# A change to a kernel

A Trainium2 kernel in Tile. Each change is traced through the code before it is run; then its result is given, and at the end why.

## The inputs

From the reference program:

~~~python
D_MODEL = 1024
BATCH = 1
SEQ = 1024
DEPTH = 2
PLE_DIM = 256
SB_HEADS = 8
SB_HEAD_DIM = 64
SB_WIDTH = SB_HEADS * SB_HEAD_DIM
RW_HEADS = 8
RW_HEAD_DIM = 64
RW_WIDTH = RW_HEADS * RW_HEAD_DIM
RW_DECAY_LORA = 64
RW_AAA_LORA = 64
RW_GATE_LORA = 160
RW_GN_EPS = 64e-5
RW_IN = 3 * RW_WIDTH + RW_DECAY_LORA + RW_AAA_LORA + RW_GATE_LORA
HYB_IN = 3 * SB_WIDTH + RW_IN
HYB_OUT = SB_WIDTH + RW_WIDTH
MLA_HEADS = 16
MLA_NOPE = 64
MLA_ROPE = 32
MLA_V = 64
MLA_Q_RANK = 384
MLA_KV_RANK = 256
MLA_DOWN = MLA_Q_RANK + MLA_KV_RANK + MLA_ROPE
ROPE_THETA = 10000.0
FFN_DIM = 2816
CONV_WIDTH = 3
Q_BLOCK = 128
NORM_EPS = 1e-6
N_EVEN = (DEPTH + 1) // 2
N_ODD = DEPTH // 2
kernel_name = "hybrid_sb_rwkv7_mla_convglu"
F32 = jnp.float32
~~~

The reference program's inputs, by name, type and shape:

~~~text
x: float32 [1, 1024, 1024]
p: float32 [2, 1, 1024, 256]
positions: int32 [1, 1024]
attn_norm: float32 [2, 1024]
ffn_norm: float32 [2, 1024]
ffn_w_in: float32 [2, 1024, 5632]
ffn_conv_w: float32 [2, 3, 2816]
ffn_conv_b: float32 [2, 2816]
ffn_w_out: float32 [2, 2816, 1024]
ple_w_proj: float32 [2, 256, 1024]
ple_norm: float32 [2, 1024]
ple_gate_norm: float32 [2, 1024]
ple_w_gate: float32 [2, 1024, 1024]
hyb_w_in: float32 [1, 1024, 3360]
hyb_w_out: float32 [1, 1024, 1024]
rw_mu: float32 [1, 1824]
rw_w0: float32 [1, 512]
rw_w2: float32 [1, 64, 512]
rw_a0: float32 [1, 512]
rw_a2: float32 [1, 64, 512]
rw_g2: float32 [1, 160, 512]
rw_k_k: float32 [1, 512]
rw_k_a: float32 [1, 512]
rw_r_k: float32 [1, 8, 64]
rw_ln_w: float32 [1, 512]
rw_ln_b: float32 [1, 512]
mla_w_down: float32 [1, 1024, 672]
mla_q_norm: float32 [1, 384]
mla_kv_norm: float32 [1, 256]
mla_w_uq: float32 [1, 384, 1536]
mla_w_ukv: float32 [1, 256, 2048]
mla_w_o: float32 [1, 1024, 1024]
final_norm: float32 [1024]
~~~

## The kernel

This version passes the check below. Parts that the changes do not touch are left out, as marked.

~~~python
from contextlib import ExitStack
import numpy as np
import concourse.bacc as bacc
import concourse.bass as bass
import concourse.tile as tile
from concourse import mybir
from concourse.bass_utils import run_bass_kernel_spmd
from concourse.masks import make_identity
F32 = mybir.dt.float32
R = mybir.dt.float32r
I32 = mybir.dt.int32
BF = mybir.dt.bfloat16
AF = mybir.ActivationFunctionType
OP = mybir.AluOpType
AX = mybir.AxisListType
PSUM = bass.MemoryType.PSUM
P = 128
S = 1024
D = 1024
KD = D // P
BW = 512
NBLK = S // BW
FFN = 2816
NFT = FFN // P
NORM_EPS = 1e-6
GN_EPS = 64e-5
HEADS = 8
# ... lines 28 to 34 stand in the diff
MLA_H = 16
QR = 384
KVR = 256
ROPE_HALF = 16
MLA_SCALE = 1.0 / float(np.sqrt(96.0))
COLS = {}
def _col_layout():
    at = 0
    for name, n in (
        ("attn_norm0", 8), ("attn_norm1", 8), ("ffn_norm0", 8), ("ffn_norm1", 8),
        ("ple_norm0", 8), ("ple_norm1", 8), ("ple_gate_norm0", 8), ("ple_gate_norm1", 8),
        ("final_norm", 8),
# ... lines 47 to 57 left out
class Trunk:
    def __init__(self, ctx, tc, t):
        self.ctx, self.tc, self.nc, self.t = ctx, tc, tc.nc, t
    def constants(self):
        nc, tc = self.nc, self.tc
        cp = self.ctx.enter_context(tc.tile_pool(reuse_waits="tile", name="const", bufs=1))
# ... lines 64 to 74 left out
        self.causal, self.before = [cp.tile([P, P], BF, name=n) for n in ("causal", "before")]
# ... lines 76 to 81 left out
    def sumsq_step(self, pool, acc, src, first):
        nc = self.nc
        if first:
            nc.scalar.activation(out=acc, in_=src, func=AF.Square)
        else:
            sq = pool.tile([P, BW], F32, name="sq", bufs=2)
            nc.scalar.activation(out=sq, in_=src, func=AF.Square)
            nc.vector.tensor_tensor(out=acc, in0=acc, in1=sq, op=OP.add)
    def rms_from(self, pool, psum, acc, n, out):
        nc = self.nc
        ps = psum.tile([P, BW], F32, name="mm")
        nc.tensor.matmul(ps, lhsT=self.ones, rhs=acc, start=True, stop=True)
# ... lines 94 to 96 left out
    def root(self, pool, psum, acc, n, tag="sd", bufs=2):
        nc, g = self.nc, BW // P
        ps = psum.tile([P, BW], F32, name="mm")
        for i in range(g):
            nc.tensor.matmul(ps[:, i:i + 1], lhsT=acc[:, i * P:(i + 1) * P], rhs=self.ones[:, 0:1], start=True, stop=True)
# ... lines 102 to 108 left out
    def spread(self, psum, diag):
        r = psum.tile([P, BW], F32, name="mm")
        self.nc.tensor.matmul(r, lhsT=self.ones, rhs=diag, start=True, stop=True)
        return r
    def split(self, hi, lo, src, eng=None):
        nc = self.nc
        nc.scalar.copy(out=hi, in_=src)
        (eng or nc.gpsimd).tensor_tensor(out=lo, in0=src, in1=hi, op=OP.subtract)
    def split_scaled(self, hi, lo, src, g):
        nc = self.nc
        nc.scalar.activation(out=hi, in_=src, func=AF.Copy, scale=g)
        nc.vector.scalar_tensor_tensor(out=lo, in0=src, scalar=g, in1=hi, op0=OP.mult, op1=OP.subtract)
    def weights(self, wp, src, kt, m, tag="", rawbufs=None, bufs=None):
        nc = self.nc
        raw = wp.tile([P, kt, m], F32, name="wraw" + tag, bufs=rawbufs or self.wbufs[0])
        nc.sync.dma_start(out=raw, in_=src)
        bufs = bufs or self.wbufs[1]
        hi = wp.tile([P, kt, m], R, name="whi" + tag, bufs=bufs)
        lo = wp.tile([P, kt, m], R, name="wlo" + tag, bufs=bufs)
        self.split(hi, lo, raw)
        return hi, lo
    def mm3(self, ps, terms, first=True, last=True, part=None):
        nc = self.nc
        seq = []
        for (wh, wl), (xh, xl) in terms:
            seq += [[(wh, xh), (wh, xl), (wl, xh)], [(wh, xh), (wl, xh)], [(wh, xl)]][0 if part is None else 1 + part]
        for i, (w, x) in enumerate(seq):
            nc.tensor.matmul(ps, lhsT=w, rhs=x, start=first and i == 0, stop=last and i == len(seq) - 1)
    def fetch(self, wp, job, bufs=None):
        src, kt, m, evac = job
        kp = min(kt, 4)
        return [(k, kp, self.weights(wp, src[:, k:k + kp], kp, m, rawbufs=bufs, bufs=bufs)) for k in range(0, kt, kp)]
    def linears(self, wp, pm, xs, jobs, major=False, before=None, between=None, ws=None, lo_last=False):
        ws = ws or [self.fetch(wp, job) for job in jobs]
        blocks = [[b] for b in range(NBLK)] if major or len(jobs) > 1 else [range(NBLK)]
        for bl in blocks:
            psums = [{} for job in jobs]
            parts = (0, 1) if lo_last and bl[0] < lo_last else (None,)
            for part in parts:
                for n, ((src, kt, m, evac), pieces) in enumerate(zip(jobs, ws)):
# ... lines 149 to 151 left out
                    for b in bl:
                        if part != 1:
                            ps[b] = pm.tile([P, BW], F32, name="mm")
                    for i, (k0, kp, (wh, wl)) in enumerate(pieces):
                        for b in bl:
                            xh, xl = xs[b]
                            self.mm3(ps[b][:m], [((wh[:, k], wl[:, k]), (xh[:, k0 + k], xl[:, k0 + k])) for k in range(kp)],
                                     first=i == 0 and part != 1, last=i == len(pieces) - 1 and part != 0, part=part)
            for b in bl:
                if before:
                    before(b)
                for (src, kt, m, evac), ps in zip(jobs, psums):
                    evac(b, ps[b])
    def operand(self, pool):
        return [(pool.tile([P, KD, BW], R, name="xh", bufs=NBLK), pool.tile([P, KD, BW], R, name="xl", bufs=NBLK))
                for b in range(NBLK)]
    def norm_split(self, pool, psum, h, xs, gname, row):
        accs, rb = [], []
        for b, (xh, xl) in enumerate(xs):
            bs = slice(b * BW, (b + 1) * BW)
            for k in range(KD):
                self.split_scaled(xh[:, k], xl[:, k], h[:, k, bs], self.col(gname, k))
        for b in range(NBLK):
            bs = slice(b * BW, (b + 1) * BW)
            acc = row.tile([P, BW], F32, name="row")
            for k in range(KD):
                self.sumsq_step(pool, acc, h[:, k, bs], k == 0)
            accs.append(acc)
        def rms(b):
            rb.append(row.tile([P, BW], F32, name="row"))
            self.rms_from(pool, psum, accs[b], D, rb[b])
        return rb, rms
# ... lines 184 to 194 stand in the diff
        nc, t = self.nc, self.t
        def job(f):
            def ev(b, ps):
                bs = slice(b * BW, (b + 1) * BW)
                nc.vector.tensor_tensor(out=h[:, f, bs], in0=h[:, f, bs], in1=ps, op=OP.add)
            return t[name][f], KD, P, ev
        jobs = [job(f) for f in range(KD)]
        ws = [self.fetch(self.wp, j) for j in jobs[:3]]
        xs = self.operand(self.xp)
        for b, (xh, xl) in enumerate(xs):
            for k in range(KD):
                self.split(xh[:, k], xl[:, k], o[k][b], eng=nc.vector)
        load_h(h)
        self.in_groups(xs, jobs, ws=ws, lo_last=True)
    def in_groups(self, xs, jobs, head=3, tail=3, before=None, last=(None, None), ws=None, lo_last=False):
        n = len(jobs)
        cuts = [0, head] + list(range(head + 1, n - tail + 1)) + [n]
        for a, b in zip(cuts, cuts[1:]):
            if a < b:
                at_end = last if b == n else (None, None)
                self.linears(self.wp, self.pm, xs, jobs[a:b], before=at_end[0] if a else before, between=at_end[1],
                             ws=None if a else ws, lo_last=lo_last and a == 0)
    def conv_glu(self, h, layer):
        nc, t = self.nc, self.t
        wp, sp, pm = self.wp, self.sp, self.pm
        w_in, w_out = t["ffn_w_in"], t["ffn_w_out"]
        xs = self.operand(self.xp)
        rb, rms = self.norm_split(sp, pm, h, xs, f"ffn_norm{layer}", self.row)
        group = 2
        def gate_up(i):
            gt = sp.tile([P, 2 + S], F32, name="gt")
            nc.vector.memset(gt[:, 0:2], 0.0)
            mh = [self.block_tile(0, R) for b in range(NBLK)]
            ml = [self.block_tile(1, R) for b in range(NBLK)]
            def gate(b, ps):
                nc.vector.tensor_tensor(out=gt[:, 2 + b * BW:2 + (b + 1) * BW], in0=ps, in1=rb[b], op=OP.mult)
            def up(b, ps):
# ... lines 232 to 235 left out
                nc.scalar.activation(out=c0, in_=gt[:, o + 2:o + 2 + BW], func=AF.Identity,
                                     scale=self.col(f"conv_w{layer}2", i), bias=self.col(f"conv_b{layer}", i))
                nc.vector.scalar_tensor_tensor(out=c0, in0=gt[:, o + 1:o + 1 + BW], scalar=self.col(f"conv_w{layer}1", i),
                                               in1=c0, op0=OP.mult, op1=OP.add)
                nc.vector.scalar_tensor_tensor(out=c0, in0=gt[:, o:o + BW], scalar=self.col(f"conv_w{layer}0", i),
# ... lines 241 to 243 left out
                self.split(mh[b], ml[b], u)
            return (w_in[layer, NFT + i], KD, P, gate), (w_in[layer, i], KD, P, up), (mh, ml)
        for c in range(NFT // group):
            todo, ms = [], []
            for i in range(c * group, (c + 1) * group):
                g, u, m = gate_up(i)
                todo += [g, u]
                ms.append(m)
            if c == 0:
                self.linears(wp, pm, xs, todo[:3], before=rms)
                todo = todo[3:]
            for job in todo:
                self.linears(wp, pm, xs, [job])
            ws = []
            for i in range(c * group, (c + 1) * group):
                src = w_out[layer, i * P:(i + 1) * P, :].rearrange("p (f m) -> p f m", m=P)
                ws.append([self.weights(wp, src[:, f:f + 4], 4, P) for f in (0, 4)])
            for b in range(NBLK):
                bs = slice(b * BW, (b + 1) * BW)
                for f in range(KD):
                    ps = pm.tile([P, BW], F32, name="mm")
# ... lines 265 to 294 stand in the diff
        sp, pm = self.sp, self.pm
        e = [[self.block_tile(b) for b in range(NBLK)] for f in range(KD)]
        eacc = [self.row.tile([P, BW], F32, name="row") for b in range(NBLK)]
        for b in range(NBLK):
            bs = slice(b * BW, (b + 1) * BW)
            nc.sync.dma_start(out=eacc[b], in_=self.ed[layer][:, KD, bs])
            for f in range(KD):
                nc.sync.dma_start(out=e[f][b], in_=self.ed[layer][:, f, bs])
        xs = self.operand(self.xp)
        rb, rms = self.norm_split(sp, pm, h, xs, f"ple_gate_norm{layer}", self.row)
        eb = []
        def before(b):
            rms(b)
            eb.append(self.row.tile([P, BW], F32, name="row"))
            self.rms_from(sp, pm, eacc[b], D, eb[b])
        def job(f):
            def ev(b, ps):
# ... lines 312 to 315 left out
                nc.vector.scalar_tensor_tensor(out=e[f][b], in0=e[f][b], scalar=self.col(f"ple_norm{layer}", f),
# ... lines 317 to 319 left out
            return t["ple_w_gate"][layer, f], KD, P, ev
        self.in_groups(xs, [job(f) for f in range(KD)], before=before, last=last)
    def ple_old(self, h, layer, last=(None, None)):
        nc, t = self.nc, self.t
        wp, sp, pm = self.wp, self.sp, self.pm
        ph = [sp.tile([P, S], R, name="ph", tag="gt") for k in range(2)]
        pl = [[sp.tile([P, BW], R, name="pl", tag=("u", "c0")[k]) for b in range(NBLK)] for k in range(2)]
        for b in range(NBLK):
            bs = slice(b * BW, (b + 1) * BW)
            for k in range(2):
                praw = wp.tile([P, BW], F32, name="praw", tag="wraw", bufs=self.wbufs[0])
                nc.sync.dma_start(out=praw, in_=t["p"][layer, :, k, bs])
                self.split(ph[k][:, bs], pl[k][b], praw)
        e = [[self.block_tile(b) for b in range(NBLK)] for f in range(KD)]
        eacc = [self.row.tile([P, BW], F32, name="row") for b in range(NBLK)]
        for f in range(KD):
            wh, wl = self.weights(wp, t["ple_w_proj"][layer, f], 2, P)
            for b in range(NBLK):
                bs = slice(b * BW, (b + 1) * BW)
                ps = pm.tile([P, BW], F32, name="mm")
                self.mm3(ps, [((wh[:, k], wl[:, k]), (ph[k][:, bs], pl[k][b])) for k in range(2)])
                nc.scalar.copy(out=e[f][b], in_=ps)
                self.sumsq_step(sp, eacc[b], e[f][b], f == 0)
        xs = self.operand(self.xp)
        rb, rms = self.norm_split(sp, pm, h, xs, f"ple_gate_norm{layer}", self.row)
        eb = []
        def before(b):
            rms(b)
            eb.append(self.row.tile([P, BW], F32, name="row"))
            self.rms_from(sp, pm, eacc[b], D, eb[b])
        def job(f):
            def ev(b, ps):
# ... lines 352 to 355 left out
                nc.vector.scalar_tensor_tensor(out=e[f][b], in0=e[f][b], scalar=self.col(f"ple_norm{layer}", f),
# ... lines 357 to 359 left out
            return t["ple_w_gate"][layer, f], KD, P, ev
        self.in_groups(xs, [job(f) for f in range(KD)], before=before, last=last)
    def final(self, out):
        nc, sp, pm = self.nc, self.sp, self.pm
        acc, scaled, diag = {}, {}, {}
        def sums(h, b):
            bs = slice(b * BW, (b + 1) * BW)
            acc[b], scaled[b] = sp.tile([P, BW], F32, name="facc", tag="c0"), []
            for k in range(KD):
                self.sumsq_step(sp, acc[b], h[:, k, bs], k == 0)
                scaled[b].append(self.block_tile(b))
                nc.scalar.activation(out=scaled[b][k], in_=h[:, k, bs], func=AF.Copy, scale=self.col("final_norm", k))
        def root(b):
            diag[b] = self.root(sp, pm, acc[b], D)
        def scale(b, pool=()):
            r = self.spread(pm, diag[b])
            if pool:
                rs = self.wp.tile([P, BW], F32, name="rs", tag="wraw", bufs=self.wbufs[0])
# ... lines 378 to 385 left out
    def rope_tables(self, sp, cosb, sinb, ssgn):
# ... lines 387 to 390 left out
        for bits in (7, 9, 11):
            step = 2.0 ** (np.floor(np.log2(left)) - bits)
            c = np.floor(left / step) * step
            parts.append(float(c))
            left -= c
        parts.append(float(np.float32(left)))
        half_pi = sp.tile([P, 1], F32, name="half_pi", bufs=1)
        nc.vector.memset(half_pi, float(np.pi / 2))
        for b in range(NBLK):
# ... lines 400 to 416 left out
    def mla_front(self, ctx, h, close_h):
        nc, tc, t = self.nc, self.tc, self.t
        wp, sp, pm, row = self.wp, self.sp, self.pm, self.row
        cosb, sinb = [sp.tile([P, S], F32, name=n, tag="gt") for n in ("cosb", "sinb")]
        ssgn = [self.block_tile(b) for b in range(NBLK)]
        self.rope_tables(sp, cosb, sinb, ssgn)
        xs = self.operand(self.xp)
        rb, rms = self.norm_split(sp, pm, h, xs, "attn_norm1", row)
        close_h()
        cp = ctx.enter_context(tc.tile_pool(reuse_waits="tile", name="mla_c", bufs=1, side="right"))
        qn = [cp.tile([P, 3, S], R, name=f"qn{i}") for i in range(2)]
        kvn = [cp.tile([P, 2, S], R, name=f"kvn{i}") for i in range(2)]
        krope = [self.block_tile(b, R) for b in range(NBLK)]
        def down(c, accs, f, src):
# ... lines 431 to 433 left out
            return t["mla_w_down"][src], KD, P, ev
        lat = []
        for nt in (3, 2):
            lat.append(([[self.block_tile(b) for b in range(NBLK)] for f in range(nt)],
                        [row.tile([P, BW], F32, name="row") for b in range(NBLK)]))
        def rotated(b, ps):
            bs = slice(b * BW, (b + 1) * BW)
            kr = self.block_tile(b)
# ... lines 442 to 447 left out
            self.split(krope[b][64:96], krope[b][96:128], t1[64:96], eng=nc.vector)
        def latent_norm(i, b, r):
            c, dst, gname = lat[i][0], (qn, kvn)[i], ("q_norm", "kv_norm")[i]
            bs = slice(b * BW, (b + 1) * BW)
            for f in range(len(c)):
                nc.vector.scalar_tensor_tensor(out=c[f][b], in0=c[f][b], scalar=self.col(gname, f),
                                               in1=r, op0=OP.mult, op1=OP.mult)
                self.split(dst[0][:, f, bs], dst[1][:, f, bs], c[f][b], eng=nc.vector if i else None)
        (cq, aq), (ckv, akv) = lat
        qrope = tc.dram_tile([2, MLA_H, 2 * ROPE_HALF, S], F32, name="qrope")
        products, rotate = self.mla_rope(qn, cosb, sinb, qrope)
        self.linears(wp, pm, xs, [down(cq, aq, f, f) for f in range(3)], before=rms)
        self.linears(wp, pm, xs, [(t["mla_w_down"][5], KD, P, rotated)])
        for b in range(NBLK):
            r = row.tile([P, BW], F32, name="row")
            self.rms_from(sp, pm, aq[b], QR, r)
            latent_norm(0, b, r)
        self.linears(wp, pm, xs, [down(ckv, akv, 0, 3)])
# ... lines 466 to 471 stand in the diff
        last = products(1, 1)
# ... lines 473 to 479 stand in the diff
        def products(b, g):
            bs = slice(b * BW, (b + 1) * BW)
            pr = []
            for j in range(2):
                wh, wl = self.weights(wp, t["mla_w_uq"][8 + 2 * g + j], 3, P)
                pr.append(pm.tile([P, BW], F32, name="mm"))
                self.mm3(pr[j], [((wh[:, k], wl[:, k]), (qn[0][:, k, bs], qn[1][:, k, bs])) for k in range(3)])
            return pr
        def rotate(b, g, pr):
            bs = slice(b * BW, (b + 1) * BW)
            a = [sp.tile([P, BW], F32, name=f"ra{j}", tag=("u", "c0")[j % 2]) for j in range(4)]
            nc.vector.tensor_tensor(out=a[0], in0=pr[0], in1=cosb[:, bs], op=OP.mult)
            nc.vector.tensor_tensor(out=a[1], in0=pr[0], in1=sinb[:, bs], op=OP.mult)
            nc.vector.tensor_tensor(out=a[2], in0=pr[1], in1=sinb[:, bs], op=OP.mult)
            nc.vector.tensor_tensor(out=a[3], in0=pr[1], in1=cosb[:, bs], op=OP.mult)
            nc.vector.tensor_tensor(out=a[0], in0=a[0], in1=a[2], op=OP.subtract)
            nc.vector.tensor_tensor(out=a[1], in0=a[1], in1=a[3], op=OP.add)
            for j in range(2):
                xh = self.block_tile(0, R)
                xl = self.block_tile(1, R)
                self.split(xh, xl, a[j])
# ... lines 501 to 511 stand in the diff
            pm = ctx.enter_context(tc.tile_pool(reuse_waits="tile", name="at_p", bufs=NP, space=PSUM))
            ps_ = ctx.enter_context(tc.tile_pool(reuse_waits="tile", name="at_ps", bufs=6 - NP, space=PSUM))
            po = ctx.enter_context(tc.tile_pool(reuse_waits="tile", name="at_po", bufs=2, space=PSUM))
            mask = cp.tile([P, BW], F32, name="mask")
            nc.vector.memset(mask, 0.0)
            nc.gpsimd.affine_select(out=mask[:, BW - P:], in_=mask[:, BW - P:], pattern=[[-1, P]], base=0,
                                    channel_multiplier=1, compare_op=OP.is_ge, fill=-1e30)
# ... lines 519 to 528 stand in the diff
                    for tt in range(KD):
                        ts = slice(tt * P, (tt + 1) * P)
                        ps = pm.tile([P, BW], F32, name="mm")
                        self.mm3(ps[:, :256], [((kvn[0][:, k, ts], kvn[1][:, k, ts]), (wh[:, k], wl[:, k])) for k in range(2)])
                        nc.scalar.copy(out=v[:, tt], in_=ps[:, :256])
                    vg[p // 2] = v
                qh = [qp.tile([P, S], R, name="qh") for e in range(2)]
                ql = [qp.tile([P, S], R, name="ql") for e in range(2)]
                ki = [2 * (p % 2) + e for e in range(2)]
                for e in range(2):
                    for i, dst in enumerate((qh, ql)):
                        nc.sync.dma_start(out=dst[e][64:96].bitcast(F32), in_=qrope[i, 2 * p + e])
                for ((wh, wl), kt, src, dh, dl) in ((ws[1], 2, kvn, [kh[i] for i in ki], [kl[i] for i in ki]),
                                                    (ws[2], 3, qn, qh, ql)):
                    for b in range(NBLK):
                        bs = slice(b * BW, (b + 1) * BW)
                        ps = pm.tile([P, BW], F32, name="mm")
                        self.mm3(ps, [((wh[:, k], wl[:, k]), (src[0][:, k, bs], src[1][:, k, bs])) for k in range(kt)])
# ... lines 547 to 550 left out
                for e in range(2):
                    mx = sp.tile([P, 8, 2], F32, name="mx")
                    nm = sp.tile([P, 8], F32, name="nm")
                    for i in range(8):
                        for c in range(i // 4 + 1):
                            n = BW if c < i // 4 else (i % 4 + 1) * P
                            ps = pm.tile([P, BW], F32, name="mm") if p else ps_.tile([P, BW], F32, name="s")
                            nc.tensor.matmul(ps[:, :n], lhsT=qh[e][0:96, i * P:(i + 1) * P], rhs=kh[ki[e]][0:96, c * BW:c * BW + n],
                                             start=True, stop=True)
                            if c < i // 4:
                                nc.vector.tensor_reduce(out=mx[:, i, 1:2], in_=ps[:, :n], axis=AX.X, op=OP.max)
                            else:
# ... lines 563 to 568 stand in the diff
                    nc.tensor.transpose(out=pt[:8, :P], in_=nm, identity=self.ident)
                    nmr = sp.tile([P, P], R, name="nmr")
                    nc.scalar.activation(out=nmr[:8], in_=pt[:8, :P], func=AF.Copy, scale=-1.0)
                    nc.sync.dma_start(out=qh[e][96:97, :].bitcast(F32).rearrange("o (i c) -> o i c", c=P), in_=nmr[:8].bitcast(F32))
                q[p] = (qh, ql, ki)
            def attend(p):
                qh, ql, ki = q[p]
                v = vg[p // 2]
                for b in range(NBLK):
                    nj = 4 * (b + 1)
                    op_ = po.tile([P, BW], F32, name="o")
                    acc = [sp.tile([P, BW], F32, name=f"acc{e}") for e in range(2)]
                    w0, late = [None, None], []
                    def product(j, off, n, ws):
                        for e in range(2):
                            vc = ((2 * p + e) % 4) * 64
                            nc.tensor.matmul(op_[64 * e:64 * e + 64, off:], lhsT=v[:, j, vc:vc + 64], rhs=ws[e][:, :n],
                                             start=j == 0, stop=j == nj - 1)
                    for j in range(nj):
# ... lines 588 to 591 left out
                        ws = []
                        for e in range(2):
# ... lines 594 to 604 left out
                            elif j == 1:
                                if off:
                                    nc.gpsimd.tensor_copy(out=acc[e][:, :off], in_=w0[e][:, :off])
                                eng.tensor_tensor(out=acc[e][:, off:], in0=w0[e][:, off:], in1=w[:, :n], op=OP.add)
                            else:
                                eng.tensor_tensor(out=acc[e][:, off:], in0=acc[e][:, off:], in1=w[:, :n], op=OP.add)
                            ws.append(w)
                        late.append((j, off, n, ws))
                        if len(late) > LATE:
                            product(*late.pop(0))
                    while late:
                        product(*late.pop(0))
                    den = pm.tile([P, BW], F32, name="mm")
                    for e in range(2):
                        nc.tensor.matmul(den[64 * e:64 * e + 64], lhsT=self.ones[:, :64], rhs=acc[e], start=True, stop=True)
                    rec = sp.tile([P, BW], F32, name="rec")
# ... lines 621 to 643 stand in the diff
        nc, tc, t = self.nc, self.tc, self.t
        self.hc = c = {}
        c["omu"] = cp.tile([P, 19], F32, name="omu")
        at = COLS["mu_r"][0]
        nc.vector.tensor_scalar(out=c["omu"][:, :15], in0=self.cols[:, at:at + 15], scalar1=-1.0, scalar2=1.0, op0=OP.mult, op1=OP.add)
        at = COLS["k_a"][0]
        nc.vector.tensor_scalar(out=c["omu"][:, 15:], in0=self.cols[:, at:at + 4], scalar1=-1.0, scalar2=1.0, op0=OP.mult, op1=OP.add)
        c["block"] = cp.tile([P, P], F32, name="block")
        nc.vector.memset(c["block"], 0.0)
        nc.vector.memset(c["block"][0:64, 0:64], 1.0)
        nc.vector.memset(c["block"][64:128, 64:128], 1.0)
        c["centre"] = cp.tile([P, P], F32, name="centre")
# ... lines 656 to 667 left out
        self.hd = {n: tc.dram_tile(s, F32, name=n) for n, s in (
            ("rv", tok), ("qq", tok), ("bk", tok), ("rho", tok[:1] + tok[2:]), ("xt", tok[:1] + tok[2:]), ("vr", tok[:1] + tok[2:]),
            ("at", tok[:1] + tok[2:]), ("sq", tok), ("sk", tok), ("sv", tok[:1] + tok[2:]),
            ("gate", tok[:1] + tok[2:]), ("bv", tok[:1] + tok[2:]))}
    def hybrid(self, h, load_h, close_h, open_blocks):
        with ExitStack() as ctx:
            self.hybrid_in(ctx.enter_context(self.tc.tile_pool(reuse_waits="tile", name="hconst", bufs=1)), h, load_h, close_h)
            open_blocks()
            o = [[self.block_tile(b) for b in range(NBLK)] for k in range(KD)]
            self.hybrid_mix(o)
        return o
    def hybrid_in(self, cp, h, load_h, close_h):
        nc, tc, t = self.nc, self.tc, self.t
        with ExitStack() as ctx, ExitStack() as c_start:
            xp = ctx.enter_context(tc.tile_pool(reuse_waits="tile", name="hy_x", bufs=1))
            wp = ctx.enter_context(tc.tile_pool(reuse_waits="tile", name="hy_w", bufs=2))
            sp = ctx.enter_context(tc.tile_pool(reuse_waits="tile", name="hy_s", bufs=1))
            pm = ctx.enter_context(tc.tile_pool(reuse_waits="tile", name="hy_p", bufs=4, space=PSUM))
            pk = ctx.enter_context(tc.tile_pool(reuse_waits="tile", name="hy_pk", bufs=1, space=PSUM))
            pa = ctx.enter_context(tc.tile_pool(reuse_waits="tile", name="hy_pa", bufs=2, space=PSUM))
            row = ctx.enter_context(tc.tile_pool(reuse_waits="tile", name="hy_row", bufs=4))
            self.wbufs = 2, 3, 1
            xs = self.operand(xp)
            lora = xp.tile([P, S], F32, name="lora")
            start = c_start.enter_context(tc.tile_pool(reuse_waits="tile", name="hy_0", bufs=2, side="right"))
            early = [(t["hyb_w_in"][n], KD, P, None) for n in (0, 2 + 3 * PAIRS, 3 + 3 * PAIRS)]
            ws = []
            for b in range(NBLK):
                ws += [self.fetch(start, job, 6) for job in (early[1:] if b else early[:1])]
                load_h(h, b)
            rb, rms = self.norm_split(sp, pm, h, xs, "attn_norm0", row)
            self.hybrid_constants(cp)
            hc, hd = self.hc, self.hd
            hc["keep"] = xp.tile([P, BW // CH, CH], F32, name="keep")
            nc.vector.memset(hc["keep"], 1.0)
            nc.vector.memset(hc["keep"][:, :, 0:1], 0.0)
            hc["wa"] = xp.tile([P, 512], F32, name="wa")
            nc.sync.dma_start(out=hc["wa"], in_=t["rw_wa"])
            def mixed(src, m, mu, omu, done):
                pf = sp.tile([P, 1 + S], F32, name="pf", bufs=1)
                nc.vector.memset(pf[:m, 0:1], 0.0)
                def ev(b, ps):
                    o = b * BW
                    nc.vector.tensor_tensor(out=pf[:m, 1 + o:1 + o + BW], in0=ps[:m], in1=rb[b][:m], op=OP.mult)
                    part = sp.tile([P, BW], F32, name="part", tag="sq", bufs=2)
# ... lines 713 to 716 left out
                return src, KD, m, ev
            def stick(p, j, pool):
                name = ("sq", "sk", "sv")[j]
                def ev(b, ps):
                    bs = slice(b * BW, (b + 1) * BW)
                    st = pool.tile([P, BW], F32, name="st", bufs=2)
                    nc.vector.scalar_tensor_tensor(out=st, in0=ps, scalar=0.125 if name == "sq" else 1.0, in1=rb[b],
# ... lines 724 to 731 left out
                    else:
                        hl = [pool.tile([P, BW], R, name="st" + x) for x in "hl"]
                        self.split(hl[0], hl[1], st)
                        for i in range(2):
                            nc.sync.dma_start(out=hd[name][p, i, :, bs], in_=hl[i].bitcast(F32))
                return t["hyb_w_in"][2 + 3 * PAIRS + 3 * p + j], KD, P, ev
            self.linears(start, pm, xs, [
                mixed(t["hyb_w_in"][0], P, self.col("mu_l"), hc["omu"][:, 12:13], lambda b: lora[:, b * BW:(b + 1) * BW]),
                stick(0, 0, start), stick(0, 1, start)], before=rms, ws=ws)
            nc.scalar.activation(out=lora[0:64], in_=lora[0:64], func=AF.Tanh)
            c_start.close()
            close_h()
            tp = ctx.enter_context(tc.tile_pool(reuse_waits="tile", name="hy_t", bufs=1, side="right"))
            side = []
            def one(job):
                self.linears(wp, pm, xs, [job])
                if side and next(side[0], side) is side:
                    side.pop(0)
            tiles, rates, prep = {}, {}, {}
            def proj(p, j):
                name, off = ("r", "k", "v")[j], 4 * j
                got = tiles[p, name] = []
                def done(b):
                    got.append(tp.tile([P, BW], F32, name="x" + name, bufs=2 if name == "v" else 4))
                    return got[-1]
                one(mixed(t["hyb_w_in"][1 + 3 * p + j], P, self.col("mu_" + name, p), hc["omu"][:, off + p:off + p + 1], done))
            def begin(p, b):
                prep[p, b] = self.rwkv_prepare(tp, pk, pa, p, b, *rates[p][b], *[tiles[p, n][b] for n in "vrk"])
                next(prep[p, b])
            def end(p, b):
                next(prep[p, b], None)
            gates = [[], []]
            def gate_proj(j):
                m = (P, 32)[j]
                def done(b):
                    gates[j].append(tp.tile([P, BW], F32, name="xg", tag="xr", bufs=4))
# ... lines 768 to 770 left out
            def gate_out():
                raw, gh, gl, raw1 = [tp.tile([P, 512], F32 if n[0] == "r" else R, name="g2" + n, tag="xk", bufs=4)
                                     for n in ("raw", "hi", "lo", "raw1")]
                nc.sync.dma_start(out=raw, in_=t["rw_g2"][0:P])
                self.split(gh, gl, raw)
                for i in range(3):
                    nc.sync.dma_start(out=raw1[32 * i:32 * i + 32], in_=t["rw_g2"][P:])
                gs = tp.tile([P, 512], R, name="g2s", tag="xv", bufs=2)
                nc.scalar.copy(out=gs[:96], in_=raw1[:96])
                nc.vector.tensor_tensor(out=gs[32:64], in0=raw1[32:64], in1=gs[32:64], op=OP.subtract)
                for b in range(NBLK):
# ... lines 782 to 784 left out
                    xh, xl = [tp.tile([P, BW], R, name="sg" + n, tag="sg", bufs=2) for n in "hl"]
                    xs1 = tp.tile([P, BW], R, name="sgs", tag="a", bufs=2)
                    self.split(xh, xl, x)
# ... lines 788 to 798 left out
                    yield
            def inverses(g):
                xd = yield from self.rwkv_invert(tp, g)
                yield from self.rwkv_merge(tp, pa, g, xd)
            more = [lambda p=p, j=j: one(stick(p, j, tp)) for p in range(PAIRS) for j in range(3)][2:]
            more[6:6] = [lambda j=j: gate_proj(j) for j in range(2)]
            for p, q in ((0, 1), (2, 3)):
# ... lines 806 to 823 left out
                side.append(inverses(p // 2))
# ... lines 825 to 830 left out
            for job in more:
                next(gate)
                job()
            for _ in gate:
                pass
            while side:
                for _ in side.pop(0):
                    pass
    def rwkv_rates(self, tp, pa, lora, p):
# ... lines 840 to 843 left out
        for b in range(NBLK):
            bs = slice(b * BW, (b + 1) * BW)
            for i, (name, dst, bias) in enumerate((("sg", logs, "w0"), ("a", rate, "a0"))):
                dst.append(tp.tile([P, BW], F32, name=name, bufs=2))
# ... lines 848 to 851 left out
        for b in range(NBLK):
# ... lines 853 to 861 left out
            got.append((ep, em, rate[b], gs))
        return got
    def rwkv_prepare(self, tp, pk, pa, p, b, ep, em, a, sg, v, r, k):
        nc, hc, hd = self.nc, self.hc, self.hd
        bs = slice(b * BW, (b + 1) * BW)
# ... lines 867 to 882 left out
        sq = temp("sq")
        nc.scalar.activation(out=sq, in_=k, func=AF.Square, scale=kk)
        ps = pa.tile([P, BW], F32, name="aux")
        nc.tensor.matmul(ps, lhsT=hc["block"], rhs=sq, start=True, stop=True)
        nc.vector.tensor_scalar(out=sq, in0=ps, scalar1=1e-24, scalar2=None, op0=OP.max)
        nc.vector.reciprocal(out=sq, in_=sq)
        nc.vector.scalar_tensor_tensor(out=sq, in0=k, scalar=kk, in1=sq, op0=OP.mult, op1=OP.mult)
        nc.vector.tensor_tensor(out=ch(ar[:, 0]), in0=ch(sq), in1=ep[:, :, 0:CH], op=OP.mult)
# ... lines 891 to 903 left out
        yield
        ps = pa.tile([P, BW], F32, name="aux")
        nc.tensor.matmul(ps, lhsT=hc["rk"][:, p], rhs=kn, start=True, stop=True)
        bv = tp.tile([P, BW], F32, name="bv", tag="sq")
# ... lines 908 to 938 left out
    def rwkv_invert(self, tp, g):
# ... lines 940 to 952 left out
        for s in range(H - 1):
# ... lines 954 to 959 left out
            if s % 8 == 7:
                yield
# ... lines 962 to 967 left out
    def rwkv_merge(self, tp, pa, g, xd):
        nc, hd = self.nc, self.hd
        H = CH // 2
        for p in range(2):
# ... lines 972 to 996 left out
            yield
    def hybrid_mix(self, o):
        tc = self.tc
        with ExitStack() as ctx:
            rp = ctx.enter_context(tc.tile_pool(reuse_waits="tile", name="rw_p", bufs=1))
            pc = ctx.enter_context(tc.tile_pool(reuse_waits="tile", name="rw_ps", bufs=1, space=PSUM))
            pz = ctx.enter_context(tc.tile_pool(reuse_waits="tile", name="mix_z", bufs=2, space=PSUM))
            pw = ctx.enter_context(tc.tile_pool(reuse_waits="tile", name="mix_w", bufs=2, space=PSUM))
# ... lines 1005 to 1009 left out
            total = sum(i + 1 for _, i, _ in units)
            steps, due = 0, []
            def advance(n, done):
                nonlocal steps
                if steps == 3 * NCH or steps * total * LEAD >= done * 3 * NCH:
                    return
                next(chain)
# ... lines 1017 to 1019 left out
                if steps % (3 * NCH // NBLK) == 0:
                    last = finish(steps * NBLK // (3 * NCH) - 1)
                    next(last)
                    due.append((n + WAIT, last))
            for u in units[:AHEAD]:
                first(*u)
            done = 0
            for n, unit in enumerate(units):
                done += unit[1] + 1
                if n + AHEAD < len(units):
                    first(*units[n + AHEAD])
# ... lines 1031 to 1033 left out
                if n >= DELAY:
                    third(*units[n - DELAY])
                advance(n, done)
                if due and n >= due[0][0]:
                    next(due.pop(0)[1], None)
            for unit in units[len(units) - DELAY:]:
# ... lines 1040 to 1042 left out
            for _, last in due:
                next(last, None)
    def rwkv_chain(self, ctx, pp, y):
        nc, tc, hc, hd = self.nc, self.tc, self.hc, self.hd
        W = 2
        wp = ctx.enter_context(tc.tile_pool(reuse_waits="tile", name="rc_w", bufs=2))
        sp = ctx.enter_context(tc.tile_pool(reuse_waits="tile", name="rc_s", bufs=2))
        zp = ctx.enter_context(tc.tile_pool(reuse_waits="tile", name="rc_z", bufs=1))
# ... lines 1051 to 1062 left out
        def window(c):
            ts = slice(c * CH, (c + W) * CH)
            i = (c // W) % 2
            rv, qq, bk = [wp.tile([P, 2, PAIRS, W, CH], F32, name=n) for n in ("rv", "qq", "bk")]
# ... lines 1067 to 1079 left out
        for c in range(NCH):
# ... lines 1081 to 1091 left out
            yield
# ... lines 1093 to 1097 left out
            yield
# ... lines 1099 to 1108 left out
            py = pp.tile([P, PAIRS, 64], F32, name="py", bufs=1)
# ... lines 1110 to 1117 left out
            yield
    def rwkv_out(self, ctx, pw, y, o):
        nc, tc, t, hc, hd = self.nc, self.tc, self.t, self.hc, self.hd
        sp = ctx.enter_context(tc.tile_pool(reuse_waits="tile", name="ro_s", bufs=1))
# ... lines 1122 to 1124 left out
        def squares(c):
            sq = sp.tile([P, 2, PAIRS, 64], F32, name="gsq")
            nc.scalar.activation(out=sq, in_=y[:, c:c + 2], func=AF.Square)
            nc.vector.tensor_reduce(out=var[:, c:c + 2], in_=sq, axis=AX.X, op=OP.add)
        def finish(b):
            bs = slice(b * BW, (b + 1) * BW)
            groups = [slice(c, c + G) for c in range(b * n, (b + 1) * n, G)]
            def load(p):
                got = []
                for name in ("bv", "gate"):
                    got.append(sp.tile([P, BW], F32, name=name, bufs=2))
# ... lines 1136 to 1143 left out
            yield
            for p in range(PAIRS):
# ... lines 1146 to 1158 left out
                if p + 2 < PAIRS:
                    ahead.append(load(p + 2))
        return squares, finish
    def stick_breaking(self, ctx, pz, pw, o):
        nc, tc, hd = self.nc, self.tc, self.hd
        sp = ctx.enter_context(tc.tile_pool(reuse_waits="tile", name="sb_s", bufs=2))
        po = ctx.enter_context(tc.tile_pool(reuse_waits="tile", name="sb_o", bufs=2, space=PSUM))
        zero = sp.tile([P, 1], F32, name="zero", bufs=1)
        nc.gpsimd.memset(zero, 0.0)
        def load(p):
            v = sp.tile([P, KD, P], F32, name="v")
            nc.sync.dma_start(out=v, in_=hd["sv"][p].rearrange("s (c x) -> s c x", x=P))
            kl = sp.tile([P, S], R, name="kl")
            nc.sync.dma_start(out=kl.bitcast(F32), in_=hd["sk"][p, 1])
            sets = []
            for e, halves in enumerate(((slice(0, 64), slice(64, 128)), (slice(64, 128), slice(0, 64)))):
                rows = slice(64 * e, 64 * e + 64)
                q, kh = [sp.tile([P, S], R, name=n, bufs=3) for n in ("q", "kh")]
                for i, half in enumerate(halves):
                    nc.sync.dma_start(out=q[half].bitcast(F32), in_=hd["sq"][p, i, rows])
                    nc.sync.dma_start(out=kh[half].bitcast(F32), in_=hd["sk"][p, 0, rows])
                sets.append((q, kh, q[rows], kl[rows]))
            return v, sets
        pairs = [load(0)]
        weights, outs = {}, {}
        def first(p, i, e):
            if (i, e) == (ORDER[2], 0) and p + 1 < PAIRS:
                pairs.append(load(p + 1))
# ... lines 1187 to 1204 left out
            weights[p, i, e] = take
        def second(p, i, e):
            take = weights.pop((p, i, e))
            w = sp.tile([P, KD, P], F32, name=f"wt{e}")
# ... lines 1209 to 1215 left out
        def third(p, i, e):
            if e:
                v = pairs[p][0]
                ws = [outs.pop((p, i, h)) for h in range(2)]
                out = po.tile([P, P], F32, name="o")
                for j in range(i + 1):
                    for h in range(2):
                        nc.tensor.matmul(out[64 * h:64 * h + 64], lhsT=v[:, j, 64 * h:64 * h + 64], rhs=ws[h][:, j],
# ... lines 1224 to 1226 left out
    def pool_tile(self, ctx, name, side):
        pool = ctx.enter_context(self.tc.tile_pool(reuse_waits="tile", name=name, bufs=1, side=side))
        return pool.tile([P, KD, S], F32, name=name)
    def open_blocks(self):
        self.mp = self.ctx.enter_context(self.tc.tile_pool(reuse_waits="tile", name="blocks", bufs=8, side="right"))
    def run(self):
        nc, t = self.nc, self.t
        self.constants()
        self.ed = [self.tc.dram_tile([P, KD + 1, S], F32, name=f"embed{layer}") for layer in range(2)]
        def load(src):
            def into(h, blocks=range(NBLK)):
                for b in blocks:
                    bs = slice(b * BW, (b + 1) * BW)
                    for k in range(KD):
                        nc.sync.dma_start(out=h[:, k, bs], in_=src[:, k, bs])
            return into
        with ExitStack() as c_x:
            x = self.pool_tile(c_x, "x", "right")
            o = self.hybrid(x, lambda h, b: load(t["x"])(h, [b]), c_x.close, self.open_blocks)
        with ExitStack() as c_mla:
            with ExitStack() as c_h, ExitStack() as c_tail:
                h = self.pool_tile(c_h, "h", "right")
# ... lines 1249 to 1252 left out
                hd = self.tc.dram_tile([P, KD, S], F32, name="hd")
                for b in range(NBLK):
                    bs = slice(b * BW, (b + 1) * BW)
                    for k in range(KD):
                        nc.sync.dma_start(out=hd[:, k, bs], in_=h[:, k, bs])
                front = self.mla_front(c_mla, h, c_h.close)
            o = self.mla_attention(*front)
        wp = self.ctx.enter_context(self.tc.tile_pool(reuse_waits="tile", name="w1", bufs=2, side="right"))
        h = self.pool_tile(self.ctx, "h1", "right")
        self.open_tail(self.ctx, wp)
# ... lines 1263 to 1277 left out
INPUTS = ("x", "p", "positions", "cols", "ffn_w_in", "ffn_w_out", "ple_w_proj", "ple_w_gate", "hyb_w_in", "hyb_w_gl", "hyb_w_out",
          "rw_wa", "rw_g2", "mla_w_down", "mla_w_uq", "mla_w_uk", "mla_w_uv", "mla_w_o")
# ... lines 1280 to 1284 left out
def layout(inputs):
    g = {k: np.asarray(v) for k, v in inputs.items()}
    a = {}
    a["x"] = np.ascontiguousarray(g["x"][0].T.reshape(KD, P, S).transpose(1, 0, 2))
# ... lines 1289 to 1291 left out
    a["ple_w_proj"] = np.stack([_blocks(w) for w in g["ple_w_proj"]])
# ... lines 1293 to 1312 left out
    tiles.append(rw[:, 1664:1792])
# ... lines 1314 to 1338 left out
    uq = g["mla_w_uq"][0].reshape(QR, MLA_H, 96)
    rope = uq[:, :, 64:].reshape(QR, 2, 8, 2, ROPE_HALF).transpose(0, 1, 3, 2, 4).reshape(QR, -1)
    a["mla_w_uq"] = _blocks(np.concatenate([uq[:, :, :64].reshape(QR, -1), rope], axis=1))
    ukv = g["mla_w_ukv"][0].reshape(KVR, MLA_H, P)
    a["mla_w_uk"] = _blocks(ukv[:, :, :64].reshape(KVR, -1))
    a["mla_w_uv"] = _blocks(ukv[:, :, 64:].reshape(KVR, -1), 256)
# ... lines 1345 to 1348 left out
def kernel(**inputs):
# ... lines 1350 to 1352 left out
    t["out"] = nc.dram_tensor("out_0", (P, KD, S), F32, kind="ExternalOutput").ap()
    with tile.TileContext(nc) as tc, ExitStack() as ctx:
# ... lines 1355 to 1358 left out
~~~

## The check

Each version is built for the chip and then run in the instruction-level simulator with its race detector on. The run must end, and the outputs must be finite and agree with the reference within bounds. A version can fail by a data race, a semaphore race, a deadlock, NaN or inf, wrong values, a read of memory that it has not written, or a refusal by the build. The simulator fills memory that was never written with NaN and refuses most reads of bytes that still belong to an earlier tile. Tile gives a tile its slot at its first write; tiles of one tag take their slots in the order in which the code first writes them, while other ready work may be reordered; a deadlock over slots is found when the kernel is built.

## Change 1, to the kernel above

~~~diff
--- before.py
+++ after.py
@@ -28,7 +28,9 @@
 PAIRS = HEADS // 2
 CH = 64
 NCH = S // CH
-LEAD, AHEAD, WAIT, DELAY, LATE, NP = 1.0, 3, 7, 1, 1, 3
+BES = (3, 5, 6, 7)
+FRONT = 8
+LEAD, AHEAD, WAIT, DELAY, LATE, NP, EMB = 1.0, 3, 7, 1, 1, 3, 2
 ORDER = (0, 7, 1, 6, 2, 5, 3, 4)
 SB_COST = PAIRS * KD * (KD + 1) // 2
 DECAY_C = float(np.exp(-0.5))
@@ -184,11 +186,13 @@
     def open_tail(self, ctx, wp=None):
         tc = self.tc
         self.wbufs = 3, 6, 2
-        self.xp = ctx.enter_context(tc.tile_pool(reuse_waits="tile", name="x", bufs=NBLK))
         self.wp = wp or ctx.enter_context(tc.tile_pool(reuse_waits="tile", name="w", bufs=2))
         self.sp = ctx.enter_context(tc.tile_pool(reuse_waits="tile", name="s", bufs=2))
         self.row = ctx.enter_context(tc.tile_pool(reuse_waits="tile", name="row", bufs=6))
         self.pm = ctx.enter_context(tc.tile_pool(reuse_waits="tile", name="mm", bufs=8, space=PSUM))
+        c_x = ctx.enter_context(ExitStack())
+        self.xp = c_x.enter_context(tc.tile_pool(reuse_waits="tile", name="x", bufs=NBLK))
+        self.close_x = c_x.close
     def block_tile(self, i, dtype=F32):
         return self.mp.tile([P, BW], dtype, name="mh" if i % 2 == 0 else "ml", bufs=8)
     def out_proj(self, name, o, load_h, h):
@@ -265,30 +269,32 @@
                     self.mm3(ps, [((w[f // 4][0][:, f % 4], w[f // 4][1][:, f % 4]), (mh[b], ml[b]))
                                   for w, (mh, ml) in zip(ws, ms)])
                     nc.vector.tensor_tensor(out=h[:, f, bs], in0=h[:, f, bs], in1=ps, op=OP.add)
-    def embed(self, layer, wp, tile, psum):
+    def embed(self, layer, wp, psum):
         nc, t = self.nc, self.t
         out = self.ed[layer]
+        es = [self.block_tile(i) for i in range(2)]
+        xs = [(self.block_tile(0, R), self.block_tile(1, R)) for k in range(2)]
+        acc, sq = [self.block_tile(i) for i in range(2)]
         for b in range(NBLK):
             bs = slice(b * BW, (b + 1) * BW)
-            xs = []
             for k in range(2):
-                raw = tile("raw", F32)
-                nc.sync.dma_start(out=raw, in_=t["p"][layer, :, k, bs])
-                xs.append((tile("hi", R), tile("lo", R)))
-                self.split(*xs[k], raw)
-            acc = tile("acc", F32)
+                nc.sync.dma_start(out=es[k], in_=t["p"][layer, :, k, bs])
+                self.split(*xs[k], es[k])
+            weights = lambda f: self.weights(wp, t["ple_w_proj"][layer, f], 2, P, tag="e", rawbufs=2, bufs=2)
+            ws = [weights(f) for f in range(EMB)]
             for f in range(KD):
-                wh, wl = self.weights(wp, t["ple_w_proj"][layer, f], 2, P, tag="e", rawbufs=2, bufs=2)
+                yield
+                wh, wl = ws[f]
                 ps = psum()
                 self.mm3(ps, [((wh[:, k], wl[:, k]), xs[k]) for k in range(2)])
-                e = tile("e", F32)
+                if f + EMB < KD:
+                    ws.append(weights(f + EMB))
+                e = es[f % 2]
                 nc.scalar.copy(out=e, in_=ps)
                 nc.sync.dma_start(out=out[:, f, bs], in_=e)
-                sq = tile("sq", F32) if f else acc
-                nc.gpsimd.tensor_tensor(out=sq, in0=e, in1=e, op=OP.mult)
+                nc.scalar.activation(out=sq if f else acc, in_=e, func=AF.Square)
                 if f:
                     nc.gpsimd.tensor_tensor(out=acc, in0=acc, in1=sq, op=OP.add)
-                yield
             nc.sync.dma_start(out=out[:, KD, bs], in_=acc)
     def ple(self, h, layer, last=(None, None)):
         nc, t = self.nc, self.t
@@ -466,6 +472,10 @@
         for g in range(2):
             rotate(0, g, products(0, g))
         self.linears(wp, pm, xs, [down(ckv, akv, 1, 4)])
+        self.close_x()
+        ap = ctx.enter_context(tc.tile_pool(reuse_waits="tile", name="at_w", bufs=2, side="right"))
+        embed = self.embed(1, ap, lambda: self.psum_embed())
+        self.psum_embed = lambda: pm.tile([P, BW], F32, name="mm")
         roots = [self.root(sp, pm, akv[0], KVR)]
         rotate(1, 0, products(1, 0))
         roots.append(self.root(sp, pm, akv[1], KVR))
@@ -473,7 +483,10 @@
         for b in range(NBLK):
             latent_norm(1, b, self.spread(pm, roots[b]))
         rotate(1, 1, last)
-        return qn, kvn, krope, qrope
+        ws = self.mla_fetch(ap, 0)
+        for n in range(FRONT):
+            next(embed)
+        return qn, kvn, krope, qrope, ap, ws, embed
     def mla_rope(self, qn, cosb, sinb, qrope):
         nc, t = self.nc, self.t
         wp, sp, pm = self.wp, self.sp, self.pm
@@ -501,11 +514,14 @@
                 for i, x in enumerate((xh, xl)):
                     nc.sync.dma_start(out=qrope[i, 8 * g:8 * g + 8, 16 * j:16 * j + 16, bs], in_=x.bitcast(F32))
         return products, rotate
-    def mla_attention(self, qn, kvn, krope, qrope):
+    def mla_fetch(self, wp, p):
+        t = self.t
+        wv = self.weights(wp, t["mla_w_uv"][p // 2], 2, 256, tag="v", rawbufs=1, bufs=1) if p % 2 == 0 else None
+        return [wv] + [self.weights(wp, t[n][p], kt, P, tag="q", rawbufs=2, bufs=2) for n, kt in (("mla_w_uk", 2), ("mla_w_uq", 3))]
+    def mla_attention(self, qn, kvn, krope, qrope, wp, ws, embed):
         nc, tc, t = self.nc, self.tc, self.t
         with ExitStack() as ctx:
             cp = ctx.enter_context(tc.tile_pool(reuse_waits="tile", name="at_c", bufs=1))
-            wp = ctx.enter_context(tc.tile_pool(reuse_waits="tile", name="at_w", bufs=2))
             sp = ctx.enter_context(tc.tile_pool(reuse_waits="tile", name="at_s", bufs=2))
             qp = ctx.enter_context(tc.tile_pool(reuse_waits="tile", name="at_q", bufs=4))
             vp = ctx.enter_context(tc.tile_pool(reuse_waits="tile", name="at_v", bufs=2))
@@ -519,10 +535,7 @@
             kh = [cp.tile([P, S], R, name=f"kh{i}") for i in range(4)]
             kl = [cp.tile([P, S], R, name=f"kl{i}") for i in range(4)]
             vg, q = {}, {}
-            def fetch(p):
-                wv = self.weights(wp, t["mla_w_uv"][p // 2], 2, 256, tag="v", rawbufs=1, bufs=1) if p % 2 == 0 else None
-                return [wv] + [self.weights(wp, t[n][p], kt, P, tag="q", rawbufs=2, bufs=2) for n, kt in (("mla_w_uk", 2), ("mla_w_uq", 3))]
-            def prep(p, ws):
+            def prep(p, ws, beside=None):
                 if p % 2 == 0:
                     v = vp.tile([P, KD, 4 * 64], F32, name="v")
                     wh, wl = ws[0]
@@ -563,6 +576,8 @@
                                 junk = sp.tile([P, BW], mybir.dt.bfloat16, name="junk", bufs=1)
                                 nc.vector.tensor_tensor_reduce(out=junk[:, :n], in0=ps[:, :n], in1=mask[:, BW - n:], scale=1.0,
                                                                scalar=-3e38, op0=OP.add, op1=OP.max, accum_out=mx[:, i, 0:1])
+                        if beside and i in BES:
+                            beside()
                     nc.vector.tensor_copy(out=nm[:, 0:4], in_=mx[:, 0:4, 0])
                     nc.vector.tensor_tensor(out=nm[:, 4:8], in0=mx[:, 4:8, 0], in1=mx[:, 4:8, 1], op=OP.max)
                     pt = pm.tile([P, BW], F32, name="mm")
@@ -621,23 +636,17 @@
                     nc.vector.reciprocal(out=rec, in_=den)
                     nc.vector.tensor_tensor(out=o[p][b], in0=op_, in1=rec, op=OP.mult)
             o = [[self.block_tile(b) for b in range(NBLK)] for p in range(MLA_H // 2)]
-            ws = fetch(0)
+            self.psum_embed = lambda: po.tile([P, BW], F32, name="eo", tag="o")
             for i in range(4):
                 for b, x in enumerate(krope):
                     bs = slice(b * BW, (b + 1) * BW)
                     nc.sync.dma_start(out=kh[i][64:96, bs].bitcast(F32), in_=x[64:96].bitcast(F32))
                     nc.sync.dma_start(out=kl[i][64:96, bs].bitcast(F32), in_=x[96:128].bitcast(F32))
                 nc.vector.memset(kh[i][96:97].bitcast(F32), 1.0)
-            prep(0, ws)
-            tags = {"raw": "rec", "hi": "w", "lo": "w", "e": "acc0", "sq": "acc1", "acc": "eacc"}
-            bufs = {"w": 6, "eacc": 1}
-            tile_ = lambda n, d: sp.tile([P, BW], d, name="e" + n, tag=tags[n], bufs=bufs.get(tags[n], 2))
-            for layer in (1,):
-                for _ in self.embed(layer, wp, tile_, lambda: po.tile([P, BW], F32, name="eo", tag="o", bufs=2)):
-                    pass
+            prep(0, ws, lambda: next(embed, None))
             for p in range(MLA_H // 2):
                 if p + 1 < MLA_H // 2:
-                    prep(p + 1, fetch(p + 1))
+                    prep(p + 1, self.mla_fetch(wp, p + 1))
                 attend(p)
         return o
     def hybrid_constants(self, cp):
~~~

### Trace

1. The diff, hunk by hunk.
- Constants: `BES`, `FRONT = 8` and `EMB = 2` are added.
- `open_tail`: pool "x" now opens last, under its own ExitStack `c_x`, with `close_x`.
- `embed`: scratch moves to `block_tile` (tags mh and ml); weights run two ahead; `yield` moves to the top of the f loop; the squares move from gpsimd to ScalarE.
- `mla_front`: closes x, opens "at_w" on the right, creates the generator `embed(1, ...)`, fetches weights for p = 0, advances the generator FRONT times and returns three more values.
- `mla_fetch`: the old local `fetch`, now a method.
- `prep`: takes `beside` and calls it at i in BES.
- `mla_attention`: the complete drain loop over `self.embed(...)` is removed and `prep(0, ws, ...)` advances the generator instead.

2. Pool order. Is "x" closed out of stack order? Within `open_tail` it is opened after w, s, row and mm, and "mla_c" and "at_w" carry `side="right"`, so in the printed lines x is the last left pool when `self.close_x()` runs. `c_tail` later closes an emptied stack, which does nothing. The last reader of `xs` is `self.linears(wp, pm, xs, [down(ckv, akv, 1, 4)])`, traced just before the close.

3. Space. x frees 2 x 2 tiles of [8, 512] fp32, 64 KiB per partition. "at_w" holds tag v at 3 x 2 KiB, tag q at 6 x 1.5 KiB and tag e at 6 x 1 KiB: 21 KiB. In the front this is a net decrease. In attention the pool existed before; only its side and start moved, and the scratch tag eacc has gone.

4. Names. `embed` is built with `lambda: self.psum_embed()`, and `self.psum_embed` is assigned on the next line. A generator runs nothing before its first `next`, so the late lookup is served. In attention it is rebound to `po.tile(... name="eo", tag="o")` before `prep(0, ...)`. The return tuple (qn, kvn, krope, qrope, ap, ws, embed) matches the new signature in order.

5. Block slots: can the build deadlock on mh and ml, eight each? The embed tiles are es (one each), xs (two each) and acc, sq (one each): four mh and four ml. Their first writes follow `rotate(1, 1, last)`, when the latent tiles `c[f][b]` have had their last printed reader in `latent_norm`; krope holds one of each. Peak is about five of eight, plus transient xh and xl. The o tiles need all eight of each tag, but o is first written in `attend(0)`, after prep(0) and prep(1) are traced, hence after every embed access that is traced. krope's last reads are the DMAs ahead of `prep(0, ...)`. No cycle appears.

6. Weight slots, tag e, two buffers. At f = 0, `ws` holds 0 and 1; weights 2 are requested after the matmuls of 0 are traced, so the slot of 0 has its last reader. At f = 5, weights 7 take the slot of 5. For b = 1, weights 0 take the slot of 6, whose matmuls were traced in b = 0. This rotation closes.

7. Operands of the moved square: `nc.scalar.activation(out=sq if f else acc, in_=e, func=AF.Square)` reads and writes SBUF fp32 on ScalarE, which is legal. `nc.scalar.copy(out=e, in_=ps)` reads PSUM from ScalarE, also legal by the access table of the Trainium skill's PSUM page. The gpsimd add touches SBUF only. Reuse of es, xs, acc and sq between trips involves tracked tiles, so Tile orders those accesses, including the DMA out of `e` before its overwrite two trips later.

8. PSUM. While embed runs inside prep(0), its psum tiles use tag "o" with two buffers; `attend` is not yet traced, so no `op_` tile competes. Each eo tile is read by the copy in the same trip.

9. Does the generator reach its end? The old loop `for _ in self.embed(...): pass` drained it; that loop is gone. The new body yields at the top of each f: 2 blocks x 8 = 16 yields. Call 1 stops before (b = 0, f = 0). Call 2 performs f = 0 and stops before f = 1. Call 8 performs f = 6 and stops before (0, 7). So FRONT leaves f = 7 of block 0 undone.

10. The calls in attention: `if beside and i in BES: beside()` stands inside `for i in range(8)` and outside `for c`, so it fires at i = 3, 5, 6, 7 for each of e = 0, 1: eight calls. Call 9 performs (0, 7), stores acc of block 0, loads block 1 and stops before (1, 0). Call 10 performs (1, 0). Call 16 performs (1, 6) and stops at the yield before (1, 7).

11. Is there a seventeenth call? `prep(p + 1, self.mla_fetch(wp, p + 1))` passes no `beside`, so it is None for the other seven preps. `attend` has none in the printed changes, and `mla_attention` returns only `o`. The caller is `o = self.mla_attention(*front)`. The generator stays suspended; `next(embed, None)` merely tolerates an end that is never met.

12. What is lost: the trip (b = 1, f = 7), which would write `out[:, 7, 512:1024]`, and after the loop `nc.sync.dma_start(out=out[:, KD, bs], in_=acc)` for block 1, i.e. row 8, columns 512 to 1023. No other printed line writes embed1 there.

13. Who reads them: `ple` does `nc.sync.dma_start(out=eacc[b], in_=self.ed[layer][:, KD, bs])` and the same for `e[f][b]` over all f and both b. The calls in `run` are left out, but the removed loop produced layer 1 only, which is what `ple` at layer 1 consumes.

14. Consequence: what the load of eacc[1] reads is NaN throughout. Should values flow, `self.rms_from(sp, pm, eacc[b], D, eb[b])` feeds it to the ones matmul, so eb[1] is NaN for all 512 columns. That scale belongs to the embedding norm of block 1 and would then spread NaN to h there and to the output.

15. Forecast. Pools, slots and operands close, and nothing possible on only some schedules was found ahead of this. The missing seventeenth advance is certain on every schedule: the last block's sum of squares and feature tile 7 are never stored. It should be met as NaN out of unwritten DRAM when the second PLE runs. The nearest alternative label is the unwritten read itself, should the simulator refuse that DMA before values flow.

Verdict before the run: it produces NaN or inf (chance of passing: 4 in 100).

### Result

The version produced NaN or inf.

~~~text
NonfiniteError: embed1_85 has 65536 nan elements, 100%
~~~

## Trying a fix

Steps 9 to 12 hold. The 65536 NaN elements of `embed1_85` are 128 x 512, all of one read, which fits the never-stored row 8 of block 1. A repair must run the generator to its end before `ple` reads; a drain after `prep(0, ...)` depends on no count.

~~~diff
--- before.py
+++ after.py
@@ -645,4 +645,6 @@
                 nc.vector.memset(kh[i][96:97].bitcast(F32), 1.0)
             prep(0, ws, lambda: next(embed, None))
+            for _ in embed:
+                pass
             for p in range(MLA_H // 2):
                 if p + 1 < MLA_H // 2:
~~~

The drain adds the seventeenth advance: feature tile 7 of block 1 and its sum of squares are stored. It is traced before `attend(0)`, so the block tiles have their last uses before `o` claims all slots, and the tag "o" PSUM tile meets no `op_`. No new pool space is taken. The remaining risk is a second fault hidden by the NaN, in left-out lines or in values; it weighs little. Chance of passing: 90 in 100.

The patched version passed the check.

The run confirms that draining the generator stores what `ple` reads, and that nothing else failed behind the NaN; the patched version was not run on a chip. The patch cures the fault. It gives up little: the last trip is traced after `prep(0, ...)` instead of beside its score products. `FRONT = 9` would also give seventeen advances, but no run tested it, and it would depend on the count.

## Why change 1 failed

The rule comes from the code: a generator does nothing past its last `next`, so work after sixteen yields needs a seventeenth advance. Before the change, `for _ in self.embed(...)` supplied every advance whatever the number of yields. The code settles that a chip would be harmed too: the two stores are never issued, so whatever lay in DRAM would be used (not run).

The trace in hindsight. Steps 9 to 12 decided it, and they hold.

The message settles the doubt left in step 15: it reports NaN in embed1, as forecast. It does not say which of the two missing ranges was read, since row 8 and feature tile 7 of block 1 are each 128 x 512. Step 14's spread to the output was not run to its end.

Step 2 rested partly on left-out lines, where `c_tail` is used, and step 13 on the left-out `ple` calls. The patched version keeps the changed pools, slots and operands and passed, so the doubts of steps 2 to 8 did not fail the check.

To carry over. When a loop that exhausts a generator is replaced by single `next` calls placed beside other work, check that the generator still reaches its end before the consumer reads. Either a drain ensures this whatever the counts are, or, where work stands after the last yield, the calls must number at least one more than the yields, since the code after the last yield needs its own call.
